# A change to a kernel

A Trainium2 kernel in raw Bass. Each change is traced through the code before it is run; then its result is given, and at the end why.

## The inputs

From the reference program:

~~~python
D_MODEL = 1024
BATCH = 1
SEQ = 1024
DEPTH = 1
DEC_BATCH = 8
DEC_SEQ = 4
PAST_LEN = 256
PAGE_SIZE = 128
MIX_WIDTH = D_MODEL
ATTN_WIDTH = MIX_WIDTH // 2
REC_WIDTH = MIX_WIDTH - ATTN_WIDTH
A_HEADS = 4
A_HD = ATTN_WIDTH // (2 * A_HEADS)
A_VD = 2 * A_HD
R_HEADS = 4
R_DK = REC_WIDTH // R_HEADS
R_DV = REC_WIDTH // R_HEADS
REC_CHUNK = 64
N_BUCKETS = 32
MAX_DISTANCE = 128
D_FF = ((8 * D_MODEL // 3 + 127) // 128) * 128
CONV_W = 3
Q_BLOCK = 128
EPS = 1e-6
IN_COLS = 3 * ATTN_WIDTH + 4 * REC_WIDTH
SPLITS = [ATTN_WIDTH, 2 * ATTN_WIDTH, 3 * ATTN_WIDTH,
          3 * ATTN_WIDTH + REC_WIDTH, 3 * ATTN_WIDTH + 2 * REC_WIDTH, 3 * ATTN_WIDTH + 3 * REC_WIDTH]
kernel_name = 'hymba_diffattn_hgrn2_convglu_step'
_drawn_inputs = setup_inputs
def setup_inputs(seed: int = 0) -> dict:
    key = jax.random.key(seed)
    ks = jax.random.split(key, 24)
    n_pages = PAST_LEN // PAGE_SIZE
    used = DEC_BATCH * n_pages
    n_phys = used + max(1, used // 4)
    nrm = lambda k, s, sc: jax.random.normal(k, s, jnp.float32) * sc
    page_table = jax.random.permutation(ks[0], n_phys)[:used].reshape(DEC_BATCH, n_pages).astype(jnp.int32)
    return {
        'x_prompt': nrm(ks[1], (BATCH, SEQ, D_MODEL), 1.0),
        'x_sample': nrm(ks[2], (DEC_BATCH, DEC_SEQ, D_MODEL), 1.0),
        'cache_k': nrm(ks[3], (DEPTH, n_phys, PAGE_SIZE, A_HEADS, 2, A_HD), 1.0),
        'cache_v': nrm(ks[4], (DEPTH, n_phys, PAGE_SIZE, A_HEADS, A_VD), 1.0),
        'page_table': page_table,
        'state_hgrn': nrm(ks[5], (DEPTH, DEC_BATCH, R_HEADS, R_DK, R_DV), 0.3),
        'state_conv': nrm(ks[6], (DEPTH, DEC_BATCH, CONV_W - 1, D_FF), 1.0),
        'rel_bias': nrm(ks[7], (N_BUCKETS, A_HEADS), 0.5),
        'norm1_g': 1.0 + nrm(ks[8], (DEPTH, D_MODEL), 0.02),
        'w_in': nrm(ks[9], (DEPTH, D_MODEL, IN_COLS), D_MODEL ** -0.5),
        'qk_norm_g': 1.0 + nrm(ks[10], (DEPTH, 2, 2, A_HD), 0.02),
        'lambda_qk': nrm(ks[11], (DEPTH, 4, A_HD), 0.1),
        'subln_g': 1.0 + nrm(ks[12], (DEPTH, A_VD), 0.02),
        'hgrn_lb': nrm(ks[13], (DEPTH + 1, REC_WIDTH), 0.1),
        'hgrn_onorm_g': 1.0 + nrm(ks[14], (DEPTH, R_DV), 0.02),
        'w_out': nrm(ks[15], (DEPTH, MIX_WIDTH, D_MODEL), MIX_WIDTH ** -0.5),
        'norm2_g': 1.0 + nrm(ks[16], (DEPTH, D_MODEL), 0.02),
        'w_gate': nrm(ks[17], (DEPTH, D_MODEL, D_FF), D_MODEL ** -0.5),
        'w_up': nrm(ks[18], (DEPTH, D_MODEL, D_FF), D_MODEL ** -0.5),
        'conv_w': nrm(ks[19], (DEPTH, CONV_W, D_FF), CONV_W ** -0.5),
        'conv_b': nrm(ks[20], (DEPTH, D_FF), 0.01),
        'w_down': nrm(ks[21], (DEPTH, D_FF, D_MODEL), D_FF ** -0.5),
    }
def setup_inputs(seed=0):
    import zlib
    import numpy as np
    out = dict(_drawn_inputs(seed))
    spreads = {}
    factors = {'qk_norm_g': 2.815,
     'subln_g': 5.941,
     'hgrn_onorm_g': 7.491,
     'norm2_g': 2.835,
     'conv_b': 8.0}
    for name, (base, spread) in spreads.items():
        noise = np.random.default_rng([zlib.crc32(name.encode()), seed]).standard_normal(out[name].shape)
        drawn = base * np.exp(spread * noise) if base else spread * noise
        out[name] = __import__('jax').numpy.asarray(drawn.astype(out[name].dtype))
    for name, factor in factors.items():
        out[name] = (out[name] * factor).astype(out[name].dtype)
    return out
~~~

## The kernel

This version passes the check below. Parts that the changes do not touch are left out, as marked.

~~~python
import math
from contextlib import ExitStack
import numpy as np
import concourse.bass as bass
from concourse import mybir
F32 = mybir.dt.float32
F32R = mybir.dt.float32r
I32 = mybir.dt.int32
ALU = mybir.AluOpType
ACT = mybir.ActivationFunctionType
AX = mybir.AxisListType
P = 128
D = 1024
KC = D // P
T = 1024
NB = 8
TS = 4
NS = NB * TS
TT = T + NS
NT = T // P
NPC = 3
PW = TT // NPC
H = 4
HD = 64
FW = H * P
PARTS = 7
FF = 2816
FC = FF // P
PAST = 256
# ... lines 30 to 35 left out
BW = 3 * P
NK = PAST + NS
# ... lines 38 to 44 stand in the diff
def piece(n):
    return slice(n * PW, (n + 1) * PW)
class Chain:
    def __init__(self, sem):
        self.sem, self.n = sem, 0
# ... lines 50 to 78 left out
    def sem(name):
        sems.append(nc.alloc_semaphore(name))
        return sems[-1]
# ... lines 82 to 84 left out
        nc.clear_and_free_semaphores(keep["last"])
    keep["last"], keep["sems"] = keep["sems"], []
# ... lines 87 to 96 left out
        last = nc.tensor.matmul(out, wlo[:, k, :], hi[:, k, :], start=False, stop=(k == chunks - 1))
    return last
Q_POS, K_POS, V_POS, F_POS, G_POS, RQ_POS, RI_POS = range(PARTS)
# ... lines 100 to 103 left out
HH_AT = ROOM
HL_AT = HH_AT + KC * TT
# ... lines 106 to 111 left out
L_USE = {0: 0, 1: 2, 2: 3, 3: 7, 4: 8, 5: 9, 6: 11, 7: 12}
SG_USE, U_USE, SO_USE, SU_USE, SA_USE, O_USE, SR_USE = 4, 5, 10, 13, 15, 17, 19
# ... lines 114 to 121 left out
def chunk_of(h, pos):
    return h * PARTS + pos
# ... lines 124 to 128 left out
def slot_of(ck):
    return 2 if ck == 2 else ck % 2
def weights_landed(ck):
    return 16 if ck == 2 else 16 * (ck // 2 + (1 if ck % 2 or ck < 2 else 0))
X_AT = [0, 1024, 2048, 3168, 4192, 5472, 7584, 8608, 9632]
# ... lines 134 to 149 stand in the diff
def level_tokens(l):
    return TT if l < SLEVELS else T
def trunk(nc, io, keep, room, at):
    with ExitStack() as ctx:
        sb, ps, sem = open_memory(nc, ctx, keep["sems"])
# ... lines 155 to 158 left out
        Q, K, ZV = part(0, TT), part(1056, TT), part(2112, TT)
        KTOK, V = tiles(3168, NT + 1), tiles(4320, NT + 1)
# ... lines 161 to 164 left out
        OA = part(15168, T)
        OR = part(16192, TT)
        ST = tiles(17248, NT + 1)
        SIN = tiles(18400, NB)
        E = part(19424, 2 * T).rearrange("p (m t) -> p m t", m=2)
# ... lines 170 to 176 left out
        hf = part(HF_AT, TT).rearrange("p (s w) -> p s w", s=NPC)
        SQK, LNK = part(SQK_AT, TT), part(LNK_AT, TT)
        skew = part(SKEW_AT, H * BW).rearrange("p (h w) -> p h w", h=H)
        lq = part(LQ_AT, 4 * HD).rearrange("p (a c) -> p a c", a=4)
        vrows = room[0:NVEC, VROWS_AT:VROWS_AT + P]
        lprod = part(LPROD_AT, 2 * HD).rearrange("p (a c) -> p a c", a=2)
        relrow = room[0:33, RELROW_AT:RELROW_AT + H * P].rearrange("p (h c) -> p h c", h=H)
        dist = room[0:33, DIST_AT:DIST_AT + BW]
        rel = sb("rel", [33, H])
# ... lines 186 to 190 left out
        smask = sb("smask", [P, 2, NS])
        xT = part(17632, KC * TT).rearrange("p (k t) -> p k t", k=KC)
        hh = at("h_hi", [P, KC, TT], HH_AT, F32R)
        hl = at("h_lo", [P, KC, TT], HL_AT, F32R)
        raw = [at(f"w_raw{s}", [P, KC, P], W2_AT if s == 2 else W_AT + s * D) for s in range(3)]
        whi = [at(f"w_hi{s}", [P, KC, P], W2_AT + D if s == 2 else W_AT + (2 + s) * D, F32R) for s in range(3)]
        wlo = [at(f"w_lo{s}", [P, KC, P], W2_AT + 2 * D if s == 2 else W_AT + (4 + s) * D, F32R) for s in range(3)]
        sdist = [at(f"sdist{t}", [33, NK], HL_AT + (t // 2) * TT + PW + (t % 2) * NK) for t in range(TS)]
        selrow = at("selrow", [33, TS, P], HL_AT + 2 * TT + PW)
        early_sq = at("early_sq", [P, D], HL_AT + 3 * TT + PW, mybir.dt.bfloat16)
        late_sq = part(OLD_SQ_AT, D)
        kp = [at(f"s_kp{j}", [P, 2, FW], HH_AT + 1024 * j) for j in range(4)]
        KT = [at(f"s_KT{j}", [P, H, PAST], HH_AT + 4096 + 1024 * j) for j in range(4)]
        V_ROOM = [at(f"s_V{j}", [P, 2, FW], HH_AT + 8192 + 1024 * j) for j in range(4)] + kp
        QZ = at("s_QZ", [P, NB, H, 32], HH_AT + 12288)
        OV = at("s_OV", [P, 2, FW], HH_AT + 13312)
# ... lines 207 to 219 left out
        rx = sb("rx", [P, NT + 1])
# ... lines 221 to 229 left out
        zp = [ps(f"z_ps{b}", [P, 512]) for b in range(2)]
        S = ps("S", [P, 2, T])
        TA = ps("TA", [P, 512])
        TB = ps("TB", [P, 512])
        ms = [S[:, 0, 0:512], S[:, 1, 0:512]]
        rec = [S[:, 0, 512:T], S[:, 1, 512:T]]
        trs = zp
# ... lines 237 to 249 stand in the diff
        raw_in = [sem(f"raw_in{s}") for s in range(3)]
        whi_ready = sem("whi_ready")
        w_ready = sem("w_ready")
        z_ready = sem("z_ready")
        z_free = sem("z_free")
# ... lines 255 to 308 left out
        with nc.Block() as block:
            @block.sync
            def _(sp):
                def load(ck):
                    h, pos = divmod(ck, PARTS)
                    sp.dma_start(raw[slot_of(ck)][:, :, :], w_view[:, COLUMNS[pos], :, h, :]).then_inc(raw_in[slot_of(ck)], 16)
                def tokens(t):
                    src, rows = x_tile(io, t)
                    sp.dma_start(x[t][0:rows, :], src).then_inc(x_in[X_GROUP[t]], 16)
                def store_x(b):
                    cols = slice(BATCH * P * b, min(BATCH * P * (b + 1), TT))
# ... lines 320 to 337 left out
                    sp.wait_ge(or_normed, h + 1)
                    sp.dma_start(io["o_d"][H + h], OR).then_inc(or_stored, 16)
# ... lines 340 to 349 stand in the diff
                sp.dma_start(lq, io["lambda_qk"].broadcast_to([P, 4, HD])).then_inc(keep["late_in"], 16)
                sp.dma_start(pt[:, :], io["page_table"].rearrange("(o b) n -> o (b n)", o=1)).then_inc(table_in, 16)
                store_x(0)
                for ck in (3, 4):
                    sp.wait_ge(w_ready, ck - 1)
                    load(ck)
                store_x(1)
                sp.wait_ge(skew_ready, H)
                sp.dma_start(io["skew"].rearrange("h p w -> p h w"), skew).then_inc(keep["skewed"], 16)
                store_x(2)
                sp.wait_ge(keep["skewed"], 16)
                for h in range(H):
                    flat = io["skew"][h].rearrange("p w -> (p w)")
                    shifted = flat[P - 1:P - 1 + P * (BW - 1)].rearrange("(p w) -> p w", w=BW - 1)
                    sp.dma_start(keep["bias"][:, h, :], shifted[:, 0:2 * P]).then_inc(keep["skewed"], 16)
                for ck in range(NCK):
                    h, pos = divmod(ck, PARTS)
                    if 2 < ck < NCK - 2:
                        sp.wait_ge(w_ready, ck + 1)
# ... lines 369 to 432 left out
            def _(pool):
                tt = nc.gpsimd.tensor_tensor
                def low(ck):
# ... lines 436 to 445 stand in the diff
                    mid = bl[:, :, 0, w - 1:w].broadcast_to([P, n // (2 * w), w])
                    tt(xl[:, :, 0, :], mid, bl[:, :, 0, :], ALU.subtract)
                    tt(xl[:, :, 1, :], bl[:, :, 1, :], mid, ALU.subtract).then_inc(d_ready, 1)
                def gated(h):
                    pool.wait_ge(gate_ready, h + 1)
                    tt(RG, RG, S2, ALU.mult).then_inc(rg_ready, 1)
# ... lines 452 to 458 left out
                def recurrence(h):
# ... lines 460 to 474 left out
                    if more:
                        low(chunk_of(h + 1, V_POS))
                    for l in (5, 6, 7):
                        u = L_USE[l - 4]
                        pool.wait_ge(rec_ready[u % 2], rec_use(h, u))
# ... lines 480 to 489 stand in the diff
                    if h == H - 1:
                        pool.wait_ge(z_ready, NPC * NCK)
                        nc.gpsimd.memset(QZ[:, :, :, :], 0.0).then_inc(qz_clear, 1)
                    recurrence(h)
                for d in range(2):
                    pool.wait_ge(mhi_ready, d + 1)
                    tt(m_lo[d][:, :, :], m_raw[:, d, :, :], m_hi[d][:, :, :].bitcast(F32), ALU.subtract).then_inc(mlo_ready, 1)
            @block.tensor
            def _(pe):
                mm = nc.tensor.matmul
                ident = keep["ident"]
                def unit(h, pos, n):
                    ck, k = chunk_of(h, pos), unit_of(h, pos, n)
                    if n == 0:
                        pe.wait_ge(w_ready, ck + 1)
                    pe.wait_ge(z_free, k - 1)
                    split_product(nc, zp[k % 2][:, 0:PW], whi[ck % 2], wlo[ck % 2], hh[:, :, piece(n)], hl[:, :, piece(n)]).then_inc(z_ready, 1)
                def sums(h, i, n):
                    j = sums_of(h, i, n)
# ... lines 509 to 514 stand in the diff
                        pe.wait_ge(qk_ln, j - 1)
                    src = SQK if (h, i) == (0, 1) else S1
                    mm(ms[j % 2][:, 0:PW], keep["blk"][:, :], src[:, piece(n)], start=True, stop=True).then_inc(qk_ms, 1)
                def to_tiles(bank, src, first, end):
                    for t in range(first, end):
                        rows = P if t < NT else NS
                        last = nc.tensor.transpose(bank[0:rows, (t - first) * P:(t - first + 1) * P], src[:, t * P:t * P + rows], ident[:, :])
                    return last
                def in_a(h, name, src, first, end):
                    if ta_use(h, name) > 1:
                        pe.wait_ge(ta_free, ta_use(h, name) - 1)
                    to_tiles(TA, src, first, end).then_inc(ta_ready, 1)
# ... lines 527 to 824 left out
                def turn_tokens(t, half):
                    rows, bank = P if t < NT else NS, (TA, TB)[half]
                    pe.wait_ge(x_in[X_GROUP[t]], X_LANDED[X_GROUP[t]])
                    if t:
                        pe.wait_ge(x_ev[half], t)
                    for j in range(4):
                        last = nc.tensor.transpose(bank[:, j * P:j * P + rows], x[t][0:rows, (half * 4 + j) * P:(half * 4 + j + 1) * P], ident[0:rows, 0:rows])
                    last.then_inc(x_tr[half], 1)
                def token_scales(b):
                    pe.wait_ge(rx_ready, b + 1)
                    if b:
                        pe.wait_ge(rb_ready, b)
                    for t in range(BATCH * b, BATCH * (b + 1)):
                        rows, at_col = P if t < NT else NS, (t - BATCH * b) * P
                        last = mm(xms[:, at_col:at_col + rows], rx[0:rows, t:t + 1].broadcast_to([rows, P]), ident[0:rows, 0:rows], start=True, stop=True)
                    last.then_inc(ms_ready, 1)
                def bias_rows(h):
                    if h >= 2:
# ... lines 843 to 848 stand in the diff
                def chunk(n, part, k):
                    j = n * KC + k
                    ck = "QKV".index(part)
                    u, whole = NPC * n + ck, piece(n)
                    if n == 0 and k == 0:
                        pe.wait_ge(w_ready, ck + 1)
# ... lines 855 to 862 stand in the diff
                    last = mm(out, wlo[ck][:, k, :], hh[:, k, whole], start=False, stop=(k == KC - 1))
                    if k == KC - 1:
                        last.then_inc(z_ready, 1)
                def first_units(n, steps):
                    for step in steps:
                        kind, rest = step[0], step[1:]
                        if kind in "QKV":
                            chunk(n, kind, int(rest))
                        elif kind == "T":
                            for half in ("a", "b") if len(rest) == 1 else (rest[1],):
                                turn_tokens(int(rest[0]), "ab".index(half))
# ... lines 874 to 890 stand in the diff
                first_units(2, UNITS_2)
# ... lines 892 to 897 left out
            def _(act):
                a = nc.scalar.activation
                link = keep["act_chain"].of(act)
                def high(ck):
                    s = slot_of(ck)
                    act.wait_ge(raw_in[s], weights_landed(ck))
                    if ck in (3, 4):
                        act.wait_ge(z_ready, unit_of(0, 4 - ck, NPC - 1) + 1)
                    elif ck > 4:
                        act.wait_ge(z_ready, NPC * (ck - 1))
                    a(whi[s][:, :, :], raw[s][:, :, :], ACT.Copy).then_inc(whi_ready, 1)
                def bank_of(k):
                    return first_z[k % NPC] if k < FIRST else zp[k % 2]
                def evict(h, pos, n, dst):
                    k = unit_of(h, pos, n)
                    act.wait_ge(z_ready, k + 1)
                    return a(dst[:, piece(n)], bank_of(k)[:, 0:PW], ACT.Copy)
                def squared(h, i, n, dst):
                    k = unit_of(h, i, n)
                    evict(h, i, n, dst)
                    if i and h:
                        act.wait_ge(qk_ms, 2 * NPC * h + n + 1)
                    squares = SQK if (h, i) == (0, 1) else S1
                    a(squares[:, piece(n)], bank_of(k)[:, 0:PW], ACT.Square).then_inc(z_free, 1)
# ... lines 922 to 1110 left out
                def token_squares(t):
                    rows = P if t < NT else NS
                    act.wait_ge(x_in[X_GROUP[t]], X_LANDED[X_GROUP[t]])
                    if t == 2 * BATCH:
                        act.wait_ge(x_tr[1], BATCH + 1)
# ... lines 1116 to 1177 stand in the diff
                squared(0, 1, 2, K)
                log(0, 0, 2)
# ... lines 1180 to 1184 left out
                evict(0, V_POS, 2, ZV).then_inc(z_free, 1)
# ... lines 1186 to 1191 left out
            def _(dve):
                v = nc.vector
                link = keep["dve_chain"].of(dve)
                def scale(h, i, z):
# ... lines 1196 to 1198 left out
                def from_a(h, name, dst, first, end):
                    rows = P if first < NT else NS
# ... lines 1201 to 1415 left out
                    link(v.tensor_tensor(sc[:, g, :], Sg[g][:, 0:NK], keep["sbias"][:, g, :], ALU.add))
# ... lines 1417 to 1482 left out
                def tokens_turned(t, half):
                    rows, bank = P if t < NT else NS, (TA, TB)[half]
# ... lines 1485 to 1493 stand in the diff
                    v.tensor_copy(rb0[:, cols], xms[:, 0:cols.stop - cols.start]).then_inc(rb_ready, 1)
                    dve.wait_ge(rb_ready, b + 1)
                def normed(n, k):
                    j = n * KC + k
                    if k == 0:
# ... lines 1499 to 1567 stand in the diff
                link(v.tensor_scalar(gsub, gsub, 1.0 - LAM_INIT, None, ALU.mult))
                scale(0, 0, Q)
                link(v.tensor_tensor(lsum[:, 0:1], lexp[:, 0:1], lexp[:, 1:2], ALU.subtract))
                link(v.tensor_scalar(keep["lam"][:, 0:1], lsum[:, 0:1], LAM_INIT, None, ALU.add))
# ... lines 1572 to 1585 left out
LAST = [("piece", 0), ("piece", 1), ("tile", 0), ("tile", 1), ("piece", 2)] + [("tile", t) for t in range(2, NT + 1)]
# ... lines 1587 to 1593 left out
def tail(nc, io, keep, room, at):
    with ExitStack() as ctx:
        sb, ps, sem = open_memory(nc, ctx, keep["sems"])
        names = ("g0", "u0", "g1", "u1", "d0", "d1")
        whi = {n: keep["m_hi"][k] for k, n in enumerate(names)}
        wlo = {n: keep["m_lo"][k] for k, n in enumerate(names)}
# ... lines 1600 to 1603 left out
        hh = at("f_hi", [P, KC, TT], HH_AT, F32R)
        hl = at("f_lo", [P, KC, TT], HL_AT, F32R)
        OA, OR = room[:, OA_AT:OA_AT + T], room[:, OR_AT:OR_AT + TT]
        acc = room[:, ACC_AT:ACC_AT + KC * TT].rearrange("p (k t) -> p k t", k=KC)
        OS, total, raw, o_first = keep["OS"], keep["total"], keep["m_raw"], keep["o_first"]
# ... lines 1609 to 1612 left out
        hf = gate[:, 0:TT].rearrange("p (s w) -> p s w", s=NPC)
# ... lines 1614 to 1624 left out
        x_back = keep["x_in"][1:1 + NPC]
# ... lines 1626 to 1630 left out
        o_in = keep["o_in"]
        osq_ready, oms_ready, orb_ready, on_ready = sem("osq_ready"), sem("oms_ready"), sem("orb_ready"), sem("osn_ready")
# ... lines 1633 to 1640 stand in the diff
        gs_ready = sem("gs_ready")
        u_ready, u_free = sem("u_ready"), sem("u_free")
# ... lines 1643 to 1669 left out
        with nc.Block() as block:
# ... lines 1671 to 1847 left out
            def _(act):
                a = nc.scalar.activation
                def high(d):
                    if d >= 6:
                        act.wait_ge(low_ready, 12)
                    act.wait_ge(raw_in[d % 3], 16 * (d // 3 + 1))
                    a(ohi[d], raw[:, d % 3, :, :], ACT.Copy).then_inc(mhi_ready, 1)
# ... lines 1855 to 1869 left out
                def part_source(n, k):
                    w = T - n * PW if n == NPC - 1 and k < H else PW
                    cols = slice(n * PW, n * PW + w)
# ... lines 1873 to 1877 left out
                def part_high(i):
                    n, k = O_SPLITS[i]
                    src, cols = part_source(n, k)
                    if k in (H - 1, 2 * H - 1):
                        if k == 2 * H - 1:
                            act.wait_ge(orn_ready, n + 1)
                    else:
# ... lines 1885 to 1891 stand in the diff
                    a(total[:, piece(n)], gp[n][:, 0:PW], ACT.Ln, bias=keep["eps"][:, 0:1], scale=1.0 / P).then_inc(sln_ready, 1)
                act.wait_ge(oms_ready, 1)
                a(rs[:, 1, :, :], oms[:, 0:H * NS].rearrange("p (h t) -> p h t", h=H), ACT.Ln, bias=keep["eps"][:, 0:1], scale=1.0 / P).then_inc(orb_ready, 1)
                act.wait_ge(sln_ready, NPC)
                for n in range(NPC):
# ... lines 1897 to 1904 stand in the diff
                        if n == 0:
                            if d + 3 < KC:
                                high(d + 3)
                            part_high(KC + 2 * d), part_high(KC + 2 * d + 1)
                        square(n, d)
                        if n == 1 and d == 0:
                            act.wait_ge(on_ready, 1)
                            a(hh[:, 0:H, new], OS[:, :, :], ACT.Copy).then_inc(ohi_ready, 1)
# ... lines 1913 to 1962 left out
                for t in range(NT + 1):
# ... lines 1964 to 1970 left out
                    a(ybuf[t % 5][0:w, 4 * P:8 * P], yp[t % 2][1][0:w, :], ACT.Copy).then_inc(y_free[1], 1)
                    act.wait_ge(y_free[0], turned_before + t + 1)
                    act.wait_ge(y_free[1], turned_before + t + 1)
# ... lines 1974 to 1979 left out
            def _(dve):
                v = nc.vector
                link = keep["dve_chain"].of(dve)
# ... lines 1983 to 1989 stand in the diff
                    j = n * KC + d
# ... lines 1991 to 1993 left out
                    else:
                        dve.wait_ge(total_ready, j)
                        v.tensor_tensor(total[:, piece(n)], total[:, piece(n)], sq[j % 2], ALU.add).then_inc(total_ready, 1)
                def scale(n, k):
                    j = n * KC + k
                    if k == 0:
                        dve.wait_ge(rb_ready, NPC + n + 1)
# ... lines 2001 to 2004 left out
                def split_low(n, k):
                    j = n * KC + k
                    dve.wait_ge(hi_ready, before + j + 1)
                    v.tensor_tensor(hl[:, k, piece(n)], hf[:, j % NPC, :], hh[:, k, piece(n)].bitcast(F32), ALU.subtract).then_inc(lo_ready, 1)
                def part_low(i):
                    n, k = O_SPLITS[i]
                    w = T - n * PW if n == NPC - 1 and k < H else PW
                    cols = slice(n * PW, n * PW + w)
                    if k == H - 1:
                        src = OA[:, cols]
                    elif k == 2 * H - 1:
                        src = OR[:, cols]
                    else:
# ... lines 2018 to 2037 stand in the diff
                            sum_up(n, d)
                        if n == 1 and d == 1:
                            dve.wait_ge(ohi_ready, 1)
                            v.tensor_tensor(hl[:, 0:H, new], OS[:, :, :], hh[:, 0:H, new].bitcast(F32), ALU.subtract).then_inc(olo_ready, 1)
# ... lines 2042 to 2055 left out
                def group(g, first, link):
                    def w(j, c):
                        return keep["vec"][:, bass.ds(g * G2 + (VECTORS["conv_w"][0] + j * FC + c), 1)]
                    def convolve(c):
                        bias = keep["vec"][:, bass.ds(g * G2 + (VECTORS["conv_b"][0] + c), 1)]
# ... lines 2061 to 2079 left out
                    def low(c):
                        dve.wait_ge(ah_ready, g * 2 + (c + 1))
                        v.tensor_tensor(alo[c][:, :], prod, ahi[c][:, :].bitcast(F32), ALU.subtract).then_inc(al_ready, 1)
# ... lines 2083 to 2123 left out
    half = np.arange(P) // HD
# ... lines 2125 to 2157 left out
def program(nc, arrays):
    io = {}
    for name, a in arrays.items():
        io[name] = nc.dram_tensor(name, a.shape, mybir.dt.from_np(a.dtype), kind="ExternalInput").ap()
    for name, shape in OUTPUTS:
        io[name] = nc.dram_tensor(name, shape, F32, kind="ExternalOutput").ap()
    for name, shape in SCRATCH:
        io[name] = nc.dram_tensor(name, shape, F32, kind="Internal").ap()
    with ExitStack() as ctx:
        sb = open_memory(nc, ctx, [])[0]
        keep = {n: sb(n, shape, dt) for n, shape, dt in (
# ... lines 2169 to 2171 left out
            ("vec", [P, NVEC], F32), ("QS", [P, H, NS], F32), ("KN", [P, H, NS], F32), ("OS", [P, H, NS], F32))}
        keep["bias"] = keep["bias_room"][:, 0:H * 2 * P].rearrange("p (h c) -> p h c", h=H)
        keep["sems"], keep["last"] = [], []
# ... lines 2175 to 2183 stand in the diff
        keep["skewed"] = ctx.enter_context(nc.semaphore("skewed"))
# ... lines 2185 to 2188 left out
        def at(name, shape, first, dt=F32):
            return nc.alloc_sbuf_tensor_at(name, shape, dt, offset=base + 4 * first)
# ... lines 2191 to 2207 left out
~~~

## The check

Each version is built for the chip and then run in the instruction-level simulator with its race detector on. The run must end, and the outputs must be finite and agree with the reference within bounds. A version can fail by a data race, a semaphore race, a deadlock, NaN or inf, wrong values, a read of memory that it has not written, or a refusal by the build. The simulator fills memory that was never written with NaN and refuses most reads of bytes that still belong to an earlier tile. The race detector takes semaphore waits and drains, with what follows from them, as order. Queue order serves between TensorE's matmuls and transposes, except in the row-tile case below; on another engine it does not order a compute instruction's write after an earlier compute instruction's read, whatever the distance. It also counts as data races, when nothing orders them, two engines on one PSUM bank and 32-partition quadrant, reads included; two matmuls from different row tiles of one tiling mode into one bank and quadrant; and two Pool instructions in which different Q7 cores both read or both write the same 16 partitions, the cores being counted from each operand's start partition. A wait on an engine's compute instruction covers its earlier compute instructions. Most reads of SBUF or PSUM bytes last written under another tensor's name are refused, padding included.

## Change 1, to the kernel above

~~~diff
--- before.py
+++ after.py
@@ -38,7 +38,7 @@
 VECTORS = {"norm1_g": (0, KC), "norm2_g": (8, KC), "conv_w": (16, 3 * FC), "conv_b": (82, FC), "qk_norm_g": (104, 2),
            "subln_g": (106, 1), "hgrn_onorm_g": (107, 1), "hgrn_lb": (108, 2 * H)}
 NVEC = 116
-TABLES = 15
+TABLES = 7
 def vector(keep, name):
     first, rows = VECTORS[name]
     return keep["vec"][:, first:first + rows]
@@ -134,16 +134,11 @@
 RB_AT, HF_AT, W2_AT, SKEW_AT, LQ_AT = 10656, 11712, 12768, 15840, 17376
 VROWS_AT, LPROD_AT, RELROW_AT, DIST_AT = 5216, 5344, 6528, 7040
 SQK_AT, LNK_AT, OLD_SQ_AT = 4192, 7584, 3168
-X_GROUP = [0, 1, 2, 3, 4, 5, 6, 6, 6]
-X_LANDED = [32, 16, 16, 16, 16, 16, 48]
+X_GROUP = [0, 1, 2, 3, 3, 3, 4, 4, 4]
+X_LANDED = [32, 16, 16, 48, 48]
 BATCH = 3
-LOW_ON_POOL = [n * KC + k for n in range(NPC) for k in range(KC) if n or k > 4]
-def lows(pool, j):
-    return len([i for i in range(j + 1) if (i in LOW_ON_POOL) == pool])
-UNITS_0 = ["Q0", "T3", "Q1", "Q2", "K0", "Q3", "K1", "T4a", "K2", "Q4", "V0", "T4b", "K3", "V1", "Q5", "V2", "T5a", "K4", "V3", "Q6", "T5b",
-           "K5", "V4", "Q7", "K6", "V5", "R1", "K7", "V6", "V7", "B2", "B3"]
-UNITS_1 = ["Q0", "Q1", "Q2", "K0", "T6", "Q3", "K1", "T7a", "Q4", "K2", "V0", "T7b", "Q5", "K3", "V1", "T8a", "Q6", "K4", "V2", "T8b", "Q7",
-           "R2", "K5", "V3", "K6", "V4", "K7", "V5", "V6", "V7", "Sq0", "Sk0"]
+UNITS_0 = ["T3", "Q0", "Q1", "T4", "Q2", "Q3", "T5", "Q4", "Q5", "Q6", "Q7", "R1"] +           ["K0", "K1", "T6a", "K2", "K3", "T6b", "B0", "B1", "K4", "K5", "T7a", "K6", "K7", "B2", "V0", "V1", "T7b", "V2", "V3", "T8a", "V4", "V5", "T8b", "V6", "V7", "B3"]
+UNITS_1 = [f"Q{k}" for k in range(KC)] + ["R2"] + [f"K{k}" for k in range(KC)] + ["E0"] + [f"V{k}" for k in range(KC)] + ["Sq0", "Sk0"]
 UNITS_2 = [f"Q{k}" for k in range(KC)] + ["Sq1", "Sk1"] + [f"K{k}" for k in range(KC)] + ["Sq2"] + [f"V{k}" for k in range(4)] + ["Sk2"] + [f"V{k}" for k in range(4, KC)]
 def blocks_of(x, w, n):
     return x[:, 0:n].rearrange("p (b s w) -> p b s w", s=2, w=w // 2)
@@ -237,13 +232,14 @@
         Sg = [S[:, 0, 0:512], S[:, 1, 0:512]]
         xms = S[:, 1, 0:512]
         first_z = zp + [S[:, 1, 512:T]]
-        pvec, psb = S[:, 1, 512:512 + NVEC], zp[1][:, 0:NK]
+        pvec, psb = S[:, 1, 512:512 + NVEC], S[:, 0, 0:NK]
         pb = [S[:, 0, 512 * (h % 2):512 * (h % 2) + BW] for h in range(H)]
         x_in = keep["x_in"]
         x_tr, x_ev = keep["turned"], keep["evicted"]
         rb_ready, hf_ready, hi_ready, lo_ready = keep["rb_ready"], keep["hf_ready"], keep["hi_ready"], keep["lo_ready"]
+        vec_in = sem("vec_in")
         tables_in, rel_ready, tab_ready, skew_ready = sem("tables_in"), sem("rel_ready"), sem("tab_ready"), sem("skew_ready")
-        std_ready = sem("std_ready")
+        std_ready, sbias_ready = sem("std_ready"), sem("sbias_ready")
         ms_ready = sem("ms_ready")
         rx_ready = sem("rx_ready")
         x_stored = sem("x_stored")
@@ -340,10 +336,17 @@
                 sp.dma_start(keep["ident"][:, :], io["c_ident"]).then_inc(x_in[0], 16)
                 for t in range(BATCH):
                     tokens(t)
-                for ck in range(3):
-                    load(ck)
-                for t in range(BATCH, NT + 1):
+                load(0)
+                for t in range(BATCH, 2 * BATCH):
                     tokens(t)
+                load(1), load(2)
+                for t in range(2 * BATCH, NT + 1):
+                    tokens(t)
+                sp.dma_start(rel[0:32, :], io["rel_bias"]).then_inc(tables_in, 16)
+                sp.dma_start(dist, io["c_dist"]).then_inc(tables_in, 16)
+                for t in range(TS):
+                    sp.dma_start(sdist[t][:, :], io["c_sdist"][:, t, :]).then_inc(tables_in, 16)
+                sp.dma_start(smask[:, :, :], io["c_smask"]).then_inc(tables_in, 16)
                 for name in ("blk", "lmask", "rowmask", "rowsel"):
                     sp.dma_start(keep[name][:, :], io[f"c_{name}"]).then_inc(keep["late_in"], 16)
                 sp.dma_start(keep["slmask"][:, :, :], io["c_slmask"]).then_inc(keep["late_in"], 16)
@@ -436,10 +439,6 @@
                     s = slot_of(ck)
                     pool.wait_ge(whi_ready, ck + 1)
                     tt(wlo[s][:, :, :], raw[s][:, :, :], whi[s][:, :, :].bitcast(F32), ALU.subtract).then_inc(w_ready, 1)
-                def token_low(j):
-                    n, k = divmod(j, KC)
-                    pool.wait_ge(hi_ready, j + 1)
-                    tt(hl[:, k, piece(n)], hf[:, j % NPC, :], hh[:, k, piece(n)].bitcast(F32), ALU.subtract).then_inc(lo_ready[1], 1)
                 def distances(h, l):
                     n, w = level_tokens(l), 2 ** l // 2
                     bl, xl = blocks_of(B, 2 ** l, n), blocks_of(X[(l - 1) % 4], 2 ** l, n)
@@ -480,10 +479,6 @@
                         distances(h, l)
                     if more:
                         low(chunk_of(h + 1, F_POS))
-                for pos in (Q_POS, K_POS, V_POS):
-                    low(chunk_of(0, pos))
-                for j in LOW_ON_POOL:
-                    token_low(j)
                 low(chunk_of(0, F_POS))
                 for h in range(H):
                     attention(h)
@@ -509,6 +504,7 @@
                     if j == 0:
                         pe.wait_ge(keep["late_in"], 6 * 16)
                         pe.wait_ge(skew_ready, H)
+                        pe.wait_ge(sbias_ready, 1)
                         pe.wait_ge(rb_ready, NPC)
                     pe.wait_ge(z_free, unit_of(h, i, n) + 1)
                     if j >= 2:
@@ -843,6 +839,8 @@
                         pe.wait_ge(skew_ready, h - 1)
                     mm(pb[h], relrow[:, h, :], dist, start=True, stop=True).then_inc(tab_ready, 1)
                 def sample_bias():
+                    pe.wait_ge(skew_ready, H - 1)
+                    pe.wait_ge(rel_ready, 2)
                     for t in range(TS):
                         last = mm(psb, selrow[:, t, :], sdist[t][:, :], start=(t == 0), stop=(t == TS - 1))
                     last.then_inc(tab_ready, 1)
@@ -855,8 +853,7 @@
                     if n and k == 0:
                         pe.wait_ge(z_free, u - 2)
                     if ck == 0:
-                        on_pool = j in LOW_ON_POOL
-                        pe.wait_ge(lo_ready[1 if on_pool else 0], lows(on_pool, j))
+                        pe.wait_ge(lo_ready, j + 1)
                     out = first_z[ck][:, 0:PW]
                     mm(out, whi[ck][:, k, :], hh[:, k, whole], start=(k == 0), stop=False)
                     mm(out, whi[ck][:, k, :], hl[:, k, whole], start=False, stop=False)
@@ -874,17 +871,17 @@
                         elif kind == "R":
                             token_scales(int(rest))
                         elif kind == "B":
+                            if rest == "0":
+                                pe.wait_ge(rel_ready, 1)
                             bias_rows(int(rest))
+                        elif kind == "E":
+                            sample_bias()
                         else:
                             sums(0, "qk".index(rest[0]), int(rest[1]))
-                turn_tokens(0, 0), turn_tokens(0, 1)
-                pe.wait_ge(tables_in, 16 * TABLES)
+                for t in range(BATCH):
+                    turn_tokens(t, 0), turn_tokens(t, 1)
+                pe.wait_ge(vec_in, 16 * len(VECTORS))
                 nc.tensor.transpose(pvec, vrows, ident[0:NVEC, 0:NVEC]).then_inc(tab_ready, 1)
-                pe.wait_ge(rel_ready, 1)
-                sample_bias()
-                turn_tokens(1, 0), turn_tokens(1, 1)
-                bias_rows(0), bias_rows(1)
-                turn_tokens(2, 0), turn_tokens(2, 1)
                 token_scales(0)
                 first_units(0, UNITS_0)
                 first_units(1, UNITS_1)
@@ -1116,62 +1113,65 @@
                     junk = early_sq if t < 2 * BATCH else late_sq
                     link(a(junk[0:rows, :], x[t][0:rows, :], ACT.Square, accum_out=rx[0:rows, t:t + 1]))
                 def token_norms(b):
-                    cols = rx[:, BATCH * b:BATCH * (b + 1)]
-                    a(cols, cols, ACT.Sqrt, bias=keep["eps"][:, 0:1], scale=1.0 / D).then_inc(std_ready, 1)
+                    whole = BATCH if b < NPC - 1 else BATCH - 1
+                    cols = rx[:, BATCH * b:BATCH * b + whole]
+                    last = a(cols, cols, ACT.Sqrt, bias=keep["eps"][:, 0:1], scale=1.0 / D)
+                    if whole < BATCH:
+                        last = a(rx[0:NS, NT:NT + 1], rx[0:NS, NT:NT + 1], ACT.Sqrt, bias=keep["eps"][0:NS, 0:1], scale=1.0 / D)
+                    last.then_inc(std_ready, 1)
                 def token_high(n, k):
                     j = n * KC + k
                     act.wait_ge(hf_ready, j + 1)
                     a(hh[:, k, piece(n)], hf[:, j % NPC, :], ACT.Copy).then_inc(hi_ready, 1)
+                def tokens_turned(t, half):
+                    rows, bank = P if t < NT else NS, (TA, TB)[half]
+                    act.wait_ge(x_tr[half], t + 1)
+                    a(xT[:, 4 * half:4 * half + 4, t * P:t * P + rows], bank[:, :].rearrange("p (k c) -> p k c", k=4)[:, :, 0:rows], ACT.Copy).then_inc(x_ev[half], 1)
                 def skew_copy(h):
-                    act.wait_ge(tab_ready, 3 + h)
+                    act.wait_ge(tab_ready, 2 + h)
                     a(skew[:, h, :], pb[h], ACT.Copy).then_inc(skew_ready, 1)
-                act.dma_start(rel[0:32, :], io["rel_bias"]).then_inc(tables_in, 16)
-                for t in range(TS):
-                    act.dma_start(sdist[t][:, :], io["c_sdist"][:, t, :]).then_inc(tables_in, 16)
-                act.dma_start(dist, io["c_dist"]).then_inc(tables_in, 16)
                 for name, view in (("norm1_g", "o (k p) -> (o k) p"), ("norm2_g", "o (k p) -> (o k) p"), ("conv_w", "o j (c p) -> (o j c) p"),
                                    ("conv_b", "o (c p) -> (o c) p"), ("qk_norm_g", "o a m d -> (o a) (m d)"), ("subln_g", "o p -> o p"),
                                    ("hgrn_onorm_g", "o p -> o p"), ("hgrn_lb", "a (h p) -> (a h) p")):
                     first, rows = VECTORS[name]
                     src = io[name] if view == "o p -> o p" else io[name].rearrange(view, **({"p": P} if "(k p)" in view or "(c p)" in view or "(h p)" in view else {}))
-                    act.dma_start(vrows[first:first + rows, :], src).then_inc(tables_in, 16)
-                act.dma_start(smask[:, :, :], io["c_smask"]).then_inc(tables_in, 16)
-                act.wait_ge(rel_ready, 1)
+                    act.dma_start(vrows[first:first + rows, :], src).then_inc(vec_in, 16)
                 for t in range(BATCH):
                     token_squares(t)
                 token_norms(0)
                 high(0)
-                token_high(0, 0), high(1), token_high(0, 1), token_high(0, 2), high(2), token_high(0, 3)
+                token_high(0, 0), tokens_turned(3, 0), token_high(0, 1)
                 token_squares(3)
-                token_high(0, 4)
+                token_high(0, 2), tokens_turned(4, 0), token_high(0, 3)
                 token_squares(4)
-                token_high(0, 5)
+                token_high(0, 4), tokens_turned(5, 0), token_high(0, 5)
                 token_squares(5)
                 token_norms(1)
-                token_high(0, 6), token_high(0, 7)
+                token_high(0, 6), high(1), token_high(0, 7)
+                high(2)
+                squared(0, 0, 0, Q)
+                token_high(1, 0), tokens_turned(6, 0)
+                token_squares(6)
+                token_high(1, 1), token_high(1, 2)
                 skew_copy(0), skew_copy(1)
-                token_high(1, 0)
-                squared(0, 0, 0, Q)
-                token_high(1, 1)
+                tokens_turned(7, 0)
+                token_squares(7)
+                token_high(1, 3), token_high(1, 4)
                 squared(0, 1, 0, K)
-                token_high(1, 2)
-                evict(0, V_POS, 0, ZV).then_inc(z_free, 1)
-                token_squares(6)
-                token_high(1, 3)
-                skew_copy(2), skew_copy(3)
-                token_squares(7)
-                token_high(1, 4)
+                token_high(1, 5), tokens_turned(8, 0)
                 token_squares(8)
                 token_norms(2)
-                for k in range(5, KC):
-                    token_high(1, k)
-                token_high(2, 0), token_high(2, 1)
+                token_high(1, 6), token_high(1, 7)
+                skew_copy(2)
+                evict(0, V_POS, 0, ZV).then_inc(z_free, 1)
+                skew_copy(3)
                 squared(0, 0, 1, Q)
-                token_high(2, 2), token_high(2, 3)
+                for k in range(4):
+                    token_high(2, k)
                 squared(0, 1, 1, K)
-                token_high(2, 4), token_high(2, 5)
+                for k in range(4, KC):
+                    token_high(2, k)
                 evict(0, V_POS, 1, ZV).then_inc(z_free, 1)
-                token_high(2, 6), token_high(2, 7)
                 log(0, 0, 0), log(0, 1, 0)
                 squared(0, 0, 2, Q)
                 log(0, 0, 1), log(0, 1, 1)
@@ -1485,9 +1485,13 @@
                     dve.wait_ge(x_tr[half], t + 1)
                     v.tensor_copy(xT[:, 4 * half:4 * half + 4, t * P:t * P + rows], bank[:, :].rearrange("p (k c) -> p k c", k=4)[:, :, 0:rows]).then_inc(x_ev[half], 1)
                 def token_inverse(b):
-                    cols = rx[:, BATCH * b:BATCH * (b + 1)]
+                    whole = BATCH if b < NPC - 1 else BATCH - 1
+                    cols = rx[:, BATCH * b:BATCH * b + whole]
                     dve.wait_ge(std_ready, b + 1)
-                    v.reciprocal(cols, cols).then_inc(rx_ready, 1)
+                    last = v.reciprocal(cols, cols)
+                    if whole < BATCH:
+                        last = v.reciprocal(rx[0:NS, NT:NT + 1], rx[0:NS, NT:NT + 1])
+                    last.then_inc(rx_ready, 1)
                 def token_scales(b):
                     cols = slice(BATCH * P * b, min(BATCH * P * (b + 1), TT))
                     dve.wait_ge(ms_ready, b + 1)
@@ -1499,69 +1503,71 @@
                         for half in range(2):
                             dve.wait_ge(x_ev[half], BATCH * (n + 1))
                     if j >= NPC:
-                        on_pool = j - NPC in LOW_ON_POOL
-                        dve.wait_ge(lo_ready[1 if on_pool else 0], lows(on_pool, j - NPC))
+                        dve.wait_ge(lo_ready, j - NPC + 1)
                     v.scalar_tensor_tensor(hf[:, j % NPC, :], xT[:, k, piece(n)], vector(keep, "norm1_g")[:, k:k + 1], rb0[:, piece(n)], ALU.mult, ALU.mult)\
                      .then_inc(hf_ready, 1)
                 def token_low(n, k):
                     j = n * KC + k
                     dve.wait_ge(hi_ready, j + 1)
-                    v.tensor_tensor(hl[:, k, piece(n)], hf[:, j % NPC, :], hh[:, k, piece(n)].bitcast(F32), ALU.subtract).then_inc(lo_ready[0], 1)
+                    v.tensor_tensor(hl[:, k, piece(n)], hf[:, j % NPC, :], hh[:, k, piece(n)].bitcast(F32), ALU.subtract).then_inc(lo_ready, 1)
+                def weight_low(ck):
+                    dve.wait_ge(whi_ready, ck + 1)
+                    v.tensor_tensor(wlo[ck][:, :, :], raw[ck][:, :, :], whi[ck][:, :, :].bitcast(F32), ALU.subtract).then_inc(w_ready, 1)
                 v.memset(keep["eps"][:, :], EPS)
-                v.memset(rx[:, :], 1.0)
                 v.memset(keep["ones"][:, :], 1.0)
                 v.memset(ATS[:, :], 0.0)
                 v.memset(selrow[:, :, :], 0.0)
                 link(v.memset(rel[32:33, :], MASKED))
-                dve.wait_ge(tables_in, 16 * TABLES)
-                v.tensor_copy(relrow, rel[:, :].rearrange("p (h o) -> p h o", o=1).broadcast_to([33, H, P]))
-                for t in range(TS):
-                    for b in range(4):
-                        out = selrow[:, t, 32 * b:32 * b + 32].rearrange("p (h m t) -> p h m t", h=H, m=2)[:, :, :, t]
-                        last = v.tensor_copy(out, rel[:, :].rearrange("p (h o) -> p h o", o=1).broadcast_to([33, H, 2]))
-                last.then_inc(rel_ready, 1)
-                tokens_turned(0, 0), tokens_turned(0, 1)
+                for t in range(BATCH):
+                    tokens_turned(t, 0), tokens_turned(t, 1)
                 dve.wait_ge(tab_ready, 1)
                 link(v.tensor_copy(keep["vec"][:, :], pvec))
-                tokens_turned(1, 0), tokens_turned(1, 1)
-                dve.wait_ge(tab_ready, 2)
-                v.tensor_copy(keep["sbias"][:, :, 0:PAST], psb[:, 0:PAST].rearrange("p (o c) -> p o c", o=1).broadcast_to([P, 2, PAST]))
-                v.tensor_tensor(keep["sbias"][:, :, PAST:NK], psb[:, PAST:NK].rearrange("p (o c) -> p o c", o=1).broadcast_to([P, 2, NS]), smask[:, :, :], ALU.add)
-                tokens_turned(2, 0), tokens_turned(2, 1)
                 token_inverse(0)
                 token_scales(0)
-                normed(0, 0), normed(0, 1), token_low(0, 0), normed(0, 2), token_low(0, 1), normed(0, 3), token_low(0, 2)
-                tokens_turned(3, 0)
-                normed(0, 4), token_low(0, 3)
-                tokens_turned(3, 1)
-                normed(0, 5), token_low(0, 4)
-                tokens_turned(4, 0)
-                normed(0, 6)
-                tokens_turned(4, 1)
+                normed(0, 0), normed(0, 1)
+                weight_low(0)
+                token_low(0, 0), tokens_turned(3, 1)
+                for k in range(1, KC):
+                    if k + 1 < KC:
+                        normed(0, k + 1)
+                    token_low(0, k)
+                    if k in (3, 5):
+                        tokens_turned(4 if k == 3 else 5, 1)
                 token_inverse(1)
-                normed(0, 7)
-                tokens_turned(5, 0), tokens_turned(5, 1)
+                weight_low(1)
                 token_scales(1)
-                normed(1, 0), normed(1, 1), normed(1, 2)
-                tokens_turned(6, 0), tokens_turned(6, 1)
-                normed(1, 3), normed(1, 4)
-                tokens_turned(7, 0)
-                normed(1, 5)
-                tokens_turned(7, 1)
+                weight_low(2)
+                dve.wait_ge(tables_in, 16 * TABLES)
+                v.tensor_copy(relrow, rel[:, :].rearrange("p (h o) -> p h o", o=1).broadcast_to([33, H, P])).then_inc(rel_ready, 1)
+                normed(1, 0), tokens_turned(6, 1)
+                for k in range(KC):
+                    if k + 1 < KC:
+                        normed(1, k + 1)
+                    token_low(1, k)
+                    if k in (2, 5):
+                        tokens_turned(7 if k == 2 else 8, 1)
                 token_inverse(2)
-                normed(1, 6)
-                tokens_turned(8, 0)
-                normed(1, 7)
-                tokens_turned(8, 1)
+                for t in range(TS):
+                    out = selrow[:, t, :].rearrange("p (b h m t) -> p b h m t", b=4, h=H, m=2)
+                    for b in range(4):
+                        last = v.tensor_copy(out[:, b, :, :, t], rel[:, :].rearrange("p (h o) -> p h o", o=1).broadcast_to([33, H, 2]))
+                last.then_inc(rel_ready, 1)
                 token_scales(2)
+                normed(2, 0)
+                for k in range(KC):
+                    if k + 1 < KC:
+                        normed(2, k + 1)
+                    token_low(2, k)
+                    if k == 3:
+                        dve.wait_ge(tab_ready, H + 2)
+                        v.tensor_copy(keep["sbias"][:, :, 0:PAST], psb[:, 0:PAST].rearrange("p (o c) -> p o c", o=1).broadcast_to([P, 2, PAST]))
+                        v.tensor_tensor(keep["sbias"][:, :, PAST:NK], psb[:, PAST:NK].rearrange("p (o c) -> p o c", o=1).broadcast_to([P, 2, NS]), smask[:, :, :], ALU.add)                         .then_inc(sbias_ready, 1)
                 dve.wait_ge(keep["late_in"], 6 * 16)
                 link(v.tensor_tensor(lprod, lq[:, 0:4:2, :], lq[:, 1:4:2, :], ALU.mult))
                 link(v.tensor_tensor(lbm[:, :], lbr[:, 0, :], lbr[:, 1, :], ALU.max))
                 v.tensor_reduce(lsum[:, :], lprod, AX.X, ALU.add)
                 for i in range(2):
                     v.tensor_tensor(lbr[:, i, :], lbr[:, i, :], lbm[:, :], ALU.subtract)
-                for k in range(KC):
-                    normed(2, k)
                 dve.wait_ge(skew_ready, H)
                 v.tensor_copy(keep["far"][:, :], skew[:, :, 0])
                 link(v.tensor_scalar(gqk[:, 0:1], gqk[:, 0:1], HD ** -0.5, None, ALU.mult))
@@ -1633,8 +1639,8 @@
         ohi_ready, olo_ready = sem("ohi_ready"), sem("olo_ready")
         rsq_ready, total_ready = sem("rsq_ready"), sem("total_ready")
         ms_ready, ln_ready = sem("f_ms_ready"), sem("f_ln_ready")
-        rb_ready, hf_ready, hi_ready, lo_ready = keep["rb_ready"], keep["hf_ready"], keep["hi_ready"], keep["lo_ready"][0]
-        before, lo_before, turned_before = NPC * KC, lows(False, NPC * KC - 1), NT + 1
+        rb_ready, hf_ready, hi_ready, lo_ready = keep["rb_ready"], keep["hf_ready"], keep["hi_ready"], keep["lo_ready"]
+        before, lo_before, turned_before = NPC * KC, NPC * KC, NT + 1
         w_ready = sem("f_w_ready")
         scr_clear, scr_in = sem("scr_clear"), sem("scr_in")
         g_ready, g_free = sem("g_ready"), sem("g_free")
@@ -1885,7 +1891,7 @@
                         act.wait_ge(o_in[n], 32)
                     a(hh[:, k, cols], src, ACT.Copy).then_inc(part_ready, 1)
                 a(rs[:, 0, :, :], OS[:, :, :], ACT.Square).then_inc(osq_ready, 1)
-                for i in range(4):
+                for i in range(KC - 1):
                     part_high(i)
                 for n in range(NPC):
                     act.wait_ge(srm_ready, n + 1)
@@ -1897,8 +1903,7 @@
                     a(total[:, piece(n)], total[:, piece(n)], ACT.Exp, scale=-0.5).then_inc(srb_ready, 1)
                 act.wait_ge(orb_ready, 1)
                 a(rs[:, 1, :, :], rs[:, 1, :, :], ACT.Exp, scale=-0.5).then_inc(orb_ready, 1)
-                for i in range(4, KC):
-                    part_high(i)
+                part_high(KC - 1)
                 high(2)
                 for n in range(NPC):
                     for d in range(KC):
@@ -1983,7 +1988,7 @@
                 def add(n, d):
                     j = n * KC + d
                     if d == 0:
-                        dve.wait_ge(x_back[n], 32)
+                        dve.wait_ge(x_back[n], X_LANDED[1 + n] + 16)
                     dve.wait_ge(m_ready, j + 1)
                     v.tensor_tensor(acc[:, d, piece(n)], acc[:, d, piece(n)], up[j % NPC][:, 0:PW], ALU.add).then_inc(m_free, 1)
                 def sum_up(n, d):
@@ -2018,20 +2023,19 @@
                         src = o_first[:, O_ORDER.index(k), :] if n == 0 else acc[:, k, cols]
                     dve.wait_ge(part_ready, i + 1)
                     v.tensor_tensor(hl[:, k, cols], src, hh[:, k, cols].bitcast(F32), ALU.subtract).then_inc(low_ready, 1)
-                for i in range(4):
+                for i in range(KC - 1):
                     part_low(i)
                 for n in range(NPC):
                     dve.wait_ge(srb_ready, n + 1)
                     v.tensor_tensor(OR[:, piece(n)], OR[:, piece(n)], total[:, piece(n)], ALU.mult).then_inc(orn_ready, 1)
-                for i in range(4, KC):
-                    part_low(i)
+                part_low(KC - 1)
                 dve.wait_ge(orb_ready, 2)
                 v.scalar_tensor_tensor(OS[:, :, :], OS[:, :, :], vector(keep, "subln_g"), rs[:, 1, :, :], ALU.mult, ALU.mult).then_inc(on_ready, 1)
                 for n in range(NPC):
                     for d in range(KC):
+                        add(n, d)
                         if n == 0:
                             part_low(KC + 2 * d), part_low(KC + 2 * d + 1)
-                        add(n, d)
                         if d:
                             sum_up(n, d - 1)
                         if d == KC - 1:
@@ -2175,9 +2179,9 @@
         for name in ("dve", "act", "pool"):
             keep[f"{name}_chain"] = Chain(ctx.enter_context(nc.semaphore(f"{name}_done")))
         keep["x_in"] = [ctx.enter_context(nc.semaphore(f"x_in{g}")) for g in range(len(X_LANDED))]
-        for name in ("turned", "evicted", "lo_ready"):
+        for name in ("turned", "evicted"):
             keep[name] = [ctx.enter_context(nc.semaphore(f"{name}{b}")) for b in range(2)]
-        for name in ("rb_ready", "hf_ready", "hi_ready"):
+        for name in ("rb_ready", "hf_ready", "hi_ready", "lo_ready"):
             keep[name] = ctx.enter_context(nc.semaphore(name))
         keep["raw_in"] = [ctx.enter_context(nc.semaphore(f"raw_in_{s}")) for s in range(3)]
         keep["late_in"] = ctx.enter_context(nc.semaphore("late_in"))
~~~

### Trace

1. Hunks in order.
- `TABLES` goes from 15 to 7. The `X_GROUP`/`X_LANDED` groups shrink to five. `LOW_ON_POOL` goes and the `UNITS_0` and `UNITS_1` lists are reordered.
- `psb` moves from `zp[1]` to `S[:, 0, 0:NK]`. `vec_in` and `sbias_ready` are new.
- SP takes over the rel, dist, sdist and smask loads, and the load order changes.
- Pool loses `token_low` and the first three `low` calls.
- PE: `sums` waits `sbias_ready`, `sample_bias` waits twice and moves to "E0", and `lo_ready` becomes one semaphore.
- ACT: some `tokens_turned`, a split `token_norms`, `skew_copy` at `2 + h`, and vector loads on `vec_in`.
- DVE: `weight_low`, all `token_low`, a late relrow write, a later selrow write, and sbias inside piece 2.
- Tail: `lo_before`, part order, and the `x_back` constant.
- Program: `lo_ready` becomes a single semaphore.

2. Do the table counts agree? On `tables_in`: rel 1, dist 1, sdist 4, smask 1, so 7 = `TABLES`. On `vec_in`: the ACT loop has eight names and `len(VECTORS)` is 8. Both agree.

3. Does `tab_ready` count right? PE issues pvec (1), B0 (2), B1 (3), B2 (4), B3 (5), E0 (6). `skew_copy(h)` waits `2 + h`, which is 2, 3, 4, 5. DVE waits `H + 2` = 6 for sbias. Each value can be met only by its own producer.

4. Is `psb` safe in its new bank? `S` is [P, 2, 1024] fp32, so `S[:, 0, 0:512]` is one bank, shared with `pb[0]`, `pb[2]` and `ms[0]`. E0 waits `skew_ready` at 3, so the copy out of `pb[2]` is done. `sums` waits `sbias_ready` before it takes `ms[0]`. `first_z[2]` and `xms` lie in other banks. The bank is ordered.

5. Does the groups change hold? `X_GROUP` puts tiles 3, 4, 5 on group 3 (48) and 6, 7, 8 on group 4 (48). Group 0 holds ident plus tile 0 (32). In the tail, `x_back` is groups 1 to 3, already at 16, 16, 48, and the wait is `X_LANDED[1 + n] + 16`, which allows one more DMA each. The matching loads are left out.

6. `token_norms(2)` with `whole` = 2 covers columns 6 and 7, then column 8 on rows 0:32. That replaces the removed `memset(rx, 1.0)`: no row is read that `token_squares` did not write. It closes.

7. The weights: DVE makes `w_ready` 1, 2, 3 for chunks 0, 1, 2. Pool's next `low` is chunk 3, which waits `whi_ready` at 4, and `high(3)` comes after `z_ready` from first-pass units that needed `w_ready` at 3. The increments are ordered.

8. Now the moved reads: where do `sdist` and `selrow` live? The unchanged lines are `sdist = [at(f"sdist{t}", [33, NK], HL_AT + (t // 2) * TT + PW + (t % 2) * NK)...` and `selrow = at("selrow", [33, TS, P], HL_AT + 2 * TT + PW)`. `TT` = 1056, `PW` = 352, `NK` = 288. `hl` is [P, KC, TT] at `HL_AT`, so `hl[:, k, piece(n)]` starts at word `k*1056 + n*352`.
- `sdist0`: words 352 to 640 of chunk 0, inside piece 1.
- `sdist1`: words 640 to 928 of chunk 0, pieces 1 and 2.
- `sdist2` and `sdist3`: the same words of chunk 1.
- `selrow`: 512 words, 352 to 864 of chunk 2, pieces 1 and 2.
These buffers are therefore borrowed from pieces 1 and 2 of `hl`, and are usable only until `token_low(1, ...)`.

9. Question: is `selrow` written and used before piece 1 of `hl`? Before the change `sample_bias()` ran before the first `first_units`. After it, DVE runs:
- the loop `for k in range(KC): ... token_low(1, k)`, where `token_low(1, 2)` writes chunk 2 words 352 to 704, over the zeros from `v.memset(selrow...)`;
- then `token_inverse(2)`;
- then 16 copies into `out[:, b, :, :, t]`, most of which write `selrow` words in that same range.
For t = 0 they fall at words 352 to 480 and for t = 1 at 480 to 608, both inside the bytes of `hl[:, 2, piece(1)]`, partitions 0 to 32.

10. Who reads those bytes? On PE, Q2 of n = 1 runs `mm(out, whi[ck][:, k, :], hl[:, k, whole], ...)` with k = 2, j = 10, after `lo_ready` at 11. K2 and V2 of n = 1 read the same bytes later.
Is Q2's read ordered before the `selrow` copies? DVE's waits before them:
- `tokens_turned(8, 1)`: `x_tr[1]` at 9, from T8b, which PE issues in `UNITS_0` before V6, so before Q2 of n = 1;
- `token_inverse(2)`: `std_ready` at 3, from ACT after `squared(0, 1, 0, K)`, which waits only for the n = 0 K unit;
- `hi_ready` up to 16, from ACT's `token_high(1, 7)`, which precedes `squared(0, 0, 1, Q)`.
The first signal that PE gives after Q2 is `ms_ready` from "R2", and DVE meets it in `token_scales(2)`, after the copies. No path leads from Q2's read to the write.
The other direction fails too: PE waits `rel_ready` at 2 only in E0, after Q2 and K2. So the `selrow` copies and the reads by Q2 and K2 of n = 1 are unordered accesses of the same bytes on two engines.

11. What does E0 itself meet? It reads `sdist0`, whose words 352 to 640 were overwritten by `token_low(1, 0)` under the name `h_lo`, and `selrow`, whose untouched columns hold `h_lo` data. That read would be refused. DVE's `token_low(2, 0)` also writes words 704 to 1056 of chunk 0, over `sdist1`, with no wait for E0. V2 of n = 1, after E0, reads `hl` bytes last written as `selrow`.

12. Other places, briefly. `early_sq` (chunk 3, words 352 to 864) is last written by `token_squares(5)`, which precedes the `token_high(1, 3)` that `token_low(1, 3)` waits for. `relrow` is written before its readers, through `rel_ready` at 1. From tile 3 on, the PSUM turns by ACT and DVE use separate banks TA and TB.

13. Weighing. The moved `sample_bias` outlives the room it borrows in `hl`. The race between the `selrow` copies and PE's n = 1 chunk-2 reads exists on every schedule, and is met before E0. The refused read of `sdist0` at E0 would follow with certainty if the race were not reported. The forecast is a data race.

Verdict before the run: it fails with a data race (chance of passing: 2 in 100).

### Result

The version failed with a data race.

~~~text
RaceCondition: Single-core race (core 0)
READ(eps) without proper synchronization with prior op WRITE(eps) which is DVE instruction #1, but this READ is only synchronized with DVE instructions through #0.
Prior Instruction I-5903 : DVE Memset out=[dt.float32@eps_set:[[1, 128], [1, 1]]] mode=Const constant=897988541 
Current Instruction I-4917 : ACT Activation wait:S[act_done]>=3 out=[dt.float32@rx_set:[[9, 128], [1, 3]]] in=[dt.float32@rx_set:[[9, 128], [1, 3]], dt.float32@eps_set:[[1, 128], [1, 1]], 0.0009765625, 0] func=ActivationFunctionType.Sqrt  update:S[std_ready]++1
~~~

## Trying a fix

ACT's Sqrt over three columns of `rx`, `token_norms(0)`, reads `eps` ordered only through DVE #0; `v.memset(keep["eps"][:, :], EPS)` is DVE #1. Its `act_done` wait at 3 covers ACT's own squares. The change deleted `act.wait_ge(rel_ready, 1)`, ACT's earlier wait on DVE. A repair needs a DVE signal after the memset and before `token_norms(0)`: `x_ev[0]` at 1, from `tokens_turned(0, 0)`. Steps 9 to 11 show the next fault: late E0 outlives its buffers in `hl`. Piece 2 of `hl` stays unused until `token_low(2, ...)`, so `sdist` fits chunks 4 to 7 (288 of 352 words) and four `selrow` tiles chunks 1 and 2, clear of `early_sq`. The sbias wait for E0 must then precede `token_low(2, 1)`. This keeps the late E0.

~~~diff
--- before.py
+++ after.py
@@ -191,6 +191,6 @@
         whi = [at(f"w_hi{s}", [P, KC, P], W2_AT + D if s == 2 else W_AT + (2 + s) * D, F32R) for s in range(3)]
         wlo = [at(f"w_lo{s}", [P, KC, P], W2_AT + 2 * D if s == 2 else W_AT + (4 + s) * D, F32R) for s in range(3)]
-        sdist = [at(f"sdist{t}", [33, NK], HL_AT + (t // 2) * TT + PW + (t % 2) * NK) for t in range(TS)]
-        selrow = at("selrow", [33, TS, P], HL_AT + 2 * TT + PW)
+        sdist = [at(f"sdist{t}", [33, NK], HL_AT + (4 + t) * TT + 2 * PW) for t in range(TS)]
+        selrow = [at(f"selrow{t}", [33, P], HL_AT + (1 + t // 2) * TT + 2 * PW + (t % 2) * P) for t in range(TS)]
         early_sq = at("early_sq", [P, D], HL_AT + 3 * TT + PW, mybir.dt.bfloat16)
         late_sq = part(OLD_SQ_AT, D)
@@ -843,5 +843,5 @@
                     pe.wait_ge(rel_ready, 2)
                     for t in range(TS):
-                        last = mm(psb, selrow[:, t, :], sdist[t][:, :], start=(t == 0), stop=(t == TS - 1))
+                        last = mm(psb, selrow[t][:, :], sdist[t][:, :], start=(t == 0), stop=(t == TS - 1))
                     last.then_inc(tab_ready, 1)
                 def chunk(n, part, k):
@@ -1139,4 +1139,5 @@
                 for t in range(BATCH):
                     token_squares(t)
+                act.wait_ge(x_ev[0], 1)
                 token_norms(0)
                 high(0)
@@ -1517,5 +1518,6 @@
                 v.memset(keep["ones"][:, :], 1.0)
                 v.memset(ATS[:, :], 0.0)
-                v.memset(selrow[:, :, :], 0.0)
+                for t in range(TS):
+                    v.memset(selrow[t][:, :], 0.0)
                 link(v.memset(rel[32:33, :], MASKED))
                 for t in range(BATCH):
@@ -1549,5 +1551,5 @@
                 token_inverse(2)
                 for t in range(TS):
-                    out = selrow[:, t, :].rearrange("p (b h m t) -> p b h m t", b=4, h=H, m=2)
+                    out = selrow[t][:, :].rearrange("p (b h m t) -> p b h m t", b=4, h=H, m=2)
                     for b in range(4):
                         last = v.tensor_copy(out[:, b, :, :, t], rel[:, :].rearrange("p (h o) -> p h o", o=1).broadcast_to([33, H, 2]))
@@ -1559,5 +1561,5 @@
                         normed(2, k + 1)
                     token_low(2, k)
-                    if k == 3:
+                    if k == 0:
                         dve.wait_ge(tab_ready, H + 2)
                         v.tensor_copy(keep["sbias"][:, :, 0:PAST], psb[:, 0:PAST].rearrange("p (o c) -> p o c", o=1).broadcast_to([P, 2, PAST]))
~~~

The new ACT wait counts a DVE increment queued behind the `eps` memset, and PE reaches tile 0 without ACT. E0 now reads bytes that no piece-0 or piece-1 write touches; DVE waits for it before overwriting any. E0 needs nothing from piece 2, so the earlier wait closes no cycle. The chief risk is a left-out ACT reader of `lsum`, which likely relied on `normed(2, ...)` following its reduction, or a left-out order in the tail's splits. Chance of passing: 60 in 100.

The patched version failed with a data race.

~~~text
RaceCondition: Single-core race (core 0)
READ(lsum) without proper synchronization with prior op WRITE(lsum) which is DVE instruction #101, but this READ is only synchronized with DVE instructions through #98.
Prior Instruction I-6090 : DVE TensorReduce wait:S[dve_done]>=4 out=[dt.float32@lsum_set:[[2, 128], [1, 2]]] in=[dt.float32@room_set+5344:[[26080, 128], [64, 2], [1, 64]]] op=AluOpType.add axis=AxisListType.X 
Current Instruction I-5050 : ACT Activation out=[dt.float32@lexp_set:[[2, 128], [1, 2]]] in=[dt.float32@lsum_set:[[2, 128], [1, 2]], 0, 1, 0] func=ActivationFunctionType.Exp 
~~~

### A second try, on top of the first

The run shows both first repairs held as far as it went: the `eps` report is gone, and this is another race that it hid. ACT's Exp reads `lsum` into `lexp`; DVE #101, `v.tensor_reduce(lsum[:, :], ...)`, writes it, and ACT knows DVE only through #98. Counting back, #99 and #100 are the two linked operations, `lprod` and `lbm`; #98 is `token_low(2, 7)`. Before the change the reduction preceded all of `normed(2, k)`, so ACT's `hf_ready` waits in `token_high(2, k)` covered it. The change put piece 2 first, and no printed DVE signal after the reduction reaches ACT before Exp. The two `lbr` subtractions lost that cover too. The block must stand before `normed(2, 0)`, behind which `hf_ready` at 17 covers all of it; the Exp itself is left out.

~~~diff
--- before.py
+++ after.py
@@ -1556,4 +1556,10 @@
                 last.then_inc(rel_ready, 1)
                 token_scales(2)
+                dve.wait_ge(keep["late_in"], 6 * 16)
+                link(v.tensor_tensor(lprod, lq[:, 0:4:2, :], lq[:, 1:4:2, :], ALU.mult))
+                link(v.tensor_tensor(lbm[:, :], lbr[:, 0, :], lbr[:, 1, :], ALU.max))
+                v.tensor_reduce(lsum[:, :], lprod, AX.X, ALU.add)
+                for i in range(2):
+                    v.tensor_tensor(lbr[:, i, :], lbr[:, i, :], lbm[:, :], ALU.subtract)
                 normed(2, 0)
                 for k in range(KC):
@@ -1565,10 +1571,4 @@
                         v.tensor_copy(keep["sbias"][:, :, 0:PAST], psb[:, 0:PAST].rearrange("p (o c) -> p o c", o=1).broadcast_to([P, 2, PAST]))
                         v.tensor_tensor(keep["sbias"][:, :, PAST:NK], psb[:, PAST:NK].rearrange("p (o c) -> p o c", o=1).broadcast_to([P, 2, NS]), smask[:, :, :], ALU.add)                         .then_inc(sbias_ready, 1)
-                dve.wait_ge(keep["late_in"], 6 * 16)
-                link(v.tensor_tensor(lprod, lq[:, 0:4:2, :], lq[:, 1:4:2, :], ALU.mult))
-                link(v.tensor_tensor(lbm[:, :], lbr[:, 0, :], lbr[:, 1, :], ALU.max))
-                v.tensor_reduce(lsum[:, :], lprod, AX.X, ALU.add)
-                for i in range(2):
-                    v.tensor_tensor(lbr[:, i, :], lbr[:, i, :], lbm[:, :], ALU.subtract)
                 dve.wait_ge(skew_ready, H)
                 v.tensor_copy(keep["far"][:, :], skew[:, :, 0])
~~~

ACT's waits for `hf_ready` from 17 on again cover `lsum` and both `lbr` writes, since DVE issues them before `normed(2, 0)`. The `late_in` wait moves earlier, but SP issues those six loads before its first wait on the weights, so no cycle closes. The link order and counts stay the same. What remains is a further hidden fault, most likely in the tail, where the reordered parts rest on the left-out `O_SPLITS`. Chance of passing: 66 in 100.

The patched version passed the check.

The runs confirm both causes, and the patched version, not run on a chip, cures both races. The buffer move out of `token_low(1, ...)`'s way was not tested alone. Two claims were wrong: piece 2 was not unused, since `early_sq` holds words 704 to 864 of chunk 3, and "must stand before `normed(2, 0)`" is too strict: before `normed(2, 7)` would do. Piece 2 gives up starting before the `late_in` wait.

## Why change 1 failed

The rule comes from the check as stated: a wait on an engine's compute instruction covers its earlier compute instructions. In the passing kernel DVE's last `selrow` copy signalled after the memset and ACT waited for it. For the second race the rule runs the other way: a signal sent before a write does not cover it.

The Trainium skill's overview calls unsynchronised access between engines a real hazard. On a chip the memset, first in DVE's queue and without a wait, would probably finish first, but nothing orders the read behind it.

The trace in hindsight. The forecast was right, but by another cause than the reported one: the trace blamed `selrow` against PE's reads of `hl`, while the reported pair is met far earlier.

Step 6 missed it. It tested `token_norms` only for `rx` rows; the removed `act.wait_ge(rel_ready, 1)` was never paired with the `eps` read. No step weighed the move of `normed(2, k)` ahead of the `lsum` reduction, which the second run reported.

Step 10 is false in "The first signal that PE gives after Q2 is `ms_ready`": Q7's `last.then_inc(z_ready, 1)` comes before R2. DVE's waits shown before the copies do not reach it, so the finding there stands.

Step 7 rests on `unit_of`, which is left out.

The fault of steps 8 to 11 holds by the code but no run reported it. The patched version lacks it: `selrow` and `sdist` move to piece 2 of chunks 1, 2 and 4 to 7 of `hl`, and DVE waits for E0 before `token_low(2, 1)`.

To carry over. When a change deletes a wait on one engine, or moves a write behind the signal that covered it, list every value another engine set up under that cover, such as a memset `eps` used as an activation bias, and find the wait, on a signal sent after the write, that now orders its first read.
